# A change to a kernel

A Trainium2 kernel in raw Bass. Each change is traced through the code before it is run; then its result is given, and at the end why.

## The inputs

From the reference program:

~~~python
D_MODEL = 1024
BATCH = 1
SEQ = 512
DEPTH = 1
A_HEADS = 4
A_QK_DIM = 64
A_V_DIM = 128
A_WIDTH = A_HEADS * A_V_DIM
B_WIDTH = 512
B_CONV = 3
C_HEADDIM = 64
C_WIDTH = 512
C_HEADS = C_WIDTH // C_HEADDIM
C_GROUPS = 2
C_HPG = C_HEADS // C_GROUPS
C_STATE = 128
C_CONV = 4
C_CONV_CH = C_WIDTH + 2 * C_GROUPS * C_STATE
DT_MIN = 1e-3
DT_MAX = 1e-1
D_HEADS = 4
D_HEAD_DIM = 128
D_WIDTH = D_HEADS * D_HEAD_DIM
Q_BLOCK = 128
N_BRANCH = 4
BRANCH_WIDTH = 512
CHUNK = 64
D_FF = 2816
FFN_CONV = 3
EPS = 1e-6
NEG = -1e30
SPLITS = (A_HEADS * A_QK_DIM, A_HEADS * A_QK_DIM, A_WIDTH, A_WIDTH, A_HEADS, A_HEADS,
          B_WIDTH, B_WIDTH, B_WIDTH,
          C_WIDTH, C_CONV_CH, C_HEADS,
          D_WIDTH, D_WIDTH, D_WIDTH,
          N_BRANCH * D_MODEL)
P_IN = sum(SPLITS)
SPLIT_POINTS = tuple(int(v) for v in np.cumsum(SPLITS)[:-1])
kernel_name = 'hybrid_gated_mlstm_shortconv_ssd_stickbreak'
_drawn_inputs = setup_inputs
def setup_inputs(seed: int = 0) -> dict:
    key = jax.random.key(seed)
    ks = jax.random.split(key, 22)
    f32 = jnp.float32
    def nrm(k, shape, scale):
        return jax.random.normal(k, shape, f32) * scale
    def gain(k, shape):
        return 1.0 + 0.1 * jax.random.normal(k, shape, f32)
    dt0 = jnp.exp(jax.random.uniform(ks[9], (DEPTH, C_HEADS), f32, math.log(DT_MIN), math.log(DT_MAX)))
    return {
        'x': nrm(ks[0], (BATCH, SEQ, D_MODEL), 1.0),
        'mix_norm_g': gain(ks[1], (DEPTH, D_MODEL)),
        'w_in': nrm(ks[2], (DEPTH, D_MODEL, P_IN), D_MODEL ** -0.5),
        'a_igate_b': nrm(ks[3], (DEPTH, A_HEADS), 0.1),
        'a_fgate_b': jnp.linspace(3.0, 6.0, A_HEADS, dtype=f32)[None, :] + nrm(ks[4], (DEPTH, A_HEADS), 0.1),
        'a_norm_g': gain(ks[5], (DEPTH, A_WIDTH)),
        'b_conv_w': nrm(ks[6], (DEPTH, B_CONV, B_WIDTH), B_CONV ** -0.5),
        'c_conv_w': nrm(ks[7], (DEPTH, C_CONV, C_CONV_CH), C_CONV ** -0.5),
        'c_conv_b': nrm(ks[8], (DEPTH, C_CONV_CH), 0.02),
        'c_dt_bias': jnp.log(jnp.expm1(dt0)),
        'c_a_log': jnp.log(jax.random.uniform(ks[10], (DEPTH, C_HEADS), f32, 1.0, 16.0)),
        'c_d_skip': gain(ks[11], (DEPTH, C_HEADS)),
        'c_norm_g': gain(ks[12], (DEPTH, C_WIDTH)),
        'w_lift': nrm(ks[13], (DEPTH, N_BRANCH, BRANCH_WIDTH, D_MODEL), BRANCH_WIDTH ** -0.5),
        'w_out': nrm(ks[14], (DEPTH, D_MODEL, D_MODEL), D_MODEL ** -0.5),
        'ffn_norm_g': gain(ks[15], (DEPTH, D_MODEL)),
        'w_up': nrm(ks[16], (DEPTH, D_MODEL, 2 * D_FF), D_MODEL ** -0.5),
        'ffn_conv_w': nrm(ks[17], (DEPTH, FFN_CONV, 2 * D_FF), FFN_CONV ** -0.5),
        'ffn_conv_b': nrm(ks[18], (DEPTH, 2 * D_FF), 0.02),
        'w_down': nrm(ks[19], (DEPTH, D_FF, D_MODEL), D_FF ** -0.5),
        'final_norm_g': gain(ks[20], (D_MODEL,)),
    }
def setup_inputs(seed=0):
    import zlib
    import numpy as np
    out = dict(_drawn_inputs(seed))
    spreads = {}
    factors = {'a_igate_b': 8.0, 'c_conv_b': 5.022, 'ffn_conv_b': 4.88}
    for name, (base, spread) in spreads.items():
        noise = np.random.default_rng([zlib.crc32(name.encode()), seed]).standard_normal(out[name].shape)
        drawn = base * np.exp(spread * noise) if base else spread * noise
        out[name] = jnp.asarray(drawn.astype(out[name].dtype))
    for name, factor in factors.items():
        out[name] = (out[name] * factor).astype(out[name].dtype)
    return out
~~~

## The kernel

This version passes the check below. Parts that the changes do not touch are left out, as marked.

~~~python
from contextlib import ExitStack
import numpy as np
import concourse.bass as bass
from concourse import mybir
ALU = mybir.AluOpType
ACT = mybir.ActivationFunctionType
F32 = mybir.dt.float32
F32R = mybir.dt.float32r
P = 128
T = 512
D = 1024
KD = D // P
FF = 2816
NFF = FF // P
NB = T // P
BLK_W = [T - P * j for j in range(NB)]
BLK_O = [sum(BLK_W[:j]) for j in range(NB)]
PACK = sum(BLK_W)
EPS = 1e-6
NEG = -1e30
LINE = 512
NCOL = 4
SLICE = [(0, 256), (256, 512), (512, 1024)]
SLICE_OF = [0, 0, 1, 1, 2, 2, 2, 2]
A_HEADS, C_HEADS, D_HEADS = 4, 8, 4
A_SCALE = 64 ** -0.5
D_SCALE = 128 ** -0.5
U_DQ, U_DK, U_DV = 0, 4, 8
U_SMALL = 12
U_AQ, U_AK, U_AV, U_AO = 13, 15, 17, 21
U_XBC, U_GL_D, U_Z, U_B = 25, 33, 45, 49
U_GL_A, U_GL_B, U_GL_C = 61, 73, 85
U_OUT = 97
U_UP = U_OUT + KD
U_DOWN = U_UP + 2 * NFF
RING = 4
HALF = D // 2
N_PLAIN = 6
N_PAIR = (NFF - N_PLAIN) // 2
N_LOAD = U_DOWN + N_PLAIN
PRODUCTS = ("P1", "P5", "P6", "P3", "P7", "P2", "P4")
U_OF = {n: N_LOAD + 4 * q for q, n in enumerate(PRODUCTS)}
GL = {U_GL_D: 0, U_GL_A: 1, U_GL_B: 0, U_GL_C: 1}
D_AT = [12 + 4 * h for h in range(D_HEADS)]
A_AT = [33 + 4 * h for h in range(A_HEADS)]
A_PAIR = [A_AT[0], A_AT[2] - 1]
C_T = 52
C_AT = [C_T + 2 + 5 * (h // 2) + 2 * (h % 2) for h in range(C_HEADS)]
C_Y = [C_AT[2 * p + 1] + 2 for p in range(4)]
C_SQ = C_Y[3] + 2
V_MIX, V_FFN, V_FIN, V_AG = 0, 8, 16, 24
V_BCW, V_CCW, V_CCB, V_CNG, V_DSK = 28, 40, 72, 80, 84
V_FCW = 88
N_VEC = V_FCW + 4 * 2 * NFF
def front_tiles():
    made = {}
    for u in range(U_OUT):
        n, who = 1, "dve"
        if u in (U_DV, U_DV + 1, U_DV + 2, U_AV, U_AV + 2):
            n = 0
        elif u == U_DV + 3:
            n = 4
        elif u in (U_AV + 1, U_AV + 3):
            n = 2
        elif U_AO <= u < U_AO + 4 or U_Z <= u < U_Z + 4:
            who = "act"
        for g in GL:
# ... lines 68 to 71 left out
def build(nc, w_stream, w_quad, xT, vecs, rowsm, finrow, out_tok):
# ... lines 73 to 81 left out
    PEEL = 4
# ... lines 83 to 89 left out
    UPS = 2 * NFF - PEEL
    def gb(o):
        return (GB + X[1:] + X[:1])[bank_of[o]]
    ctx = ExitStack()
    base = 16512
    def at(name, shape, dt, offset):
        return nc.alloc_sbuf_tensor_at(name, shape, dt, offset=offset)
    class Map:
        def __init__(self, offset):
            self.at = offset
        def put(self, name, shape, dt=F32):
            size = 4 * int(np.prod(shape[1:]))
            t = at(name, shape, dt, self.at)
            self.at += (size + 31) // 32 * 32
            return t
    m = Map(base)
    raw = m.put("raw", [P, RING, 1024])
    w_hi = m.put("w_hi", [P, RING, 1024], F32R)
    w_lo = m.put("w_lo", [P, RING, 1024], F32R)
# ... lines 109 to 185 left out
    TURNED = g.at
    def quarter(name, dt=F32):
        return g.put(name, [P, N_PAIR, 2 * P], dt)
    A11_AT = g.at
    a11_hi, a11_lo = quarter("a11_hi", F32R), quarter("a11_lo", F32R)
    a12_hi, a12_lo = quarter("a12_hi", F32R), quarter("a12_lo", F32R)
    A22_AT = g.at
    a22, a5, s2, s4 = (quarter(n) for n in ("a22", "a5", "s2", "s4"))
    assert g.at <= Y1 - 3 * 4 * T
    g.at = Y1 - 3 * 4 * T
    f_sq = g.put("f_sq", [P, T])
    f_ac = g.put("f_ac", [P, T])
    f_rs = g.put("f_rs", [P, T])
    XN_LO = base + 3 * RING * 4096 + KD * 4 * T
    S3_AT = XN_LO + 4 * 4 * T
    s3 = at("s3", [P, N_PAIR, 2 * P], F32, S3_AT)
    QB = N_PAIR * 2 * P * 4
    def low(name, offset):
        return at(name, [P, N_PAIR, 2 * P], F32R, offset)
    h5, h2, h4, h3, h22 = (low(n, o) for n, o in (("h5", XN_LO), ("h2", F0 + 5 * 4 * T), ("h4", A11_AT),
                                                  ("h3", A11_AT + QB), ("h22", XN_LO)))
    l22, l5, l2, l4 = (low(n, A22_AT + q * QB) for q, n in enumerate(("l22", "l5", "l2", "l4")))
    l3 = low("l3", S3_AT)
    wr = at("wr", [P, RING, 1024], F32, Y1)
    wr2 = at("wr2", [P, RING, 1024], F32, F0 + 5 * 4 * T + QB)
    assert F0 + 5 * 4 * T + QB + 16384 <= A11_AT
    SPLIT = [(a5, h5, l5), (s2, h2, l2), (s4, h4, l4), (s3, h3, l3), (a22, h22, l22)]
    x1 = at("x1", [P, KD, T], F32, C0 + 5 * 4 * T)
    assert TURNED + KD * 4 * T <= C0 + 5 * 4 * T
    x2 = at("x2", [P, NB, D], F32, base + 3 * RING * 4096)
    fin_bc = at("fin_bc", [P, D], F32, F0 + 2 * 4 * T)
    x1_turned = at("x1_turned", [P, KD, T], F32, TURNED)
    xg, st = f_cv[:, 0, :, :], f_ac
    GB = [ctx.enter_context(nc.psum_tensor(f"gb{i}", [P, T], F32)) for i in range(4)]
    X = [ctx.enter_context(nc.psum_tensor(f"xb{i}", [P, T], F32)) for i in range(4)]
    DOWN_PS = X + [GB[(TILES0 + BANK0 + q) % 4] for q in range(4)]
    Q11, Q12, Q21, Q22 = range(4)
    PLAIN_ORDER = (0, 1, 4, 5, 2, 3, 6, 7)
    T_ADDS = [(Q12, "P5"), (Q22, "P6"), (Q12, "P7"), (Q21, "P4")]
    STAGE = [(t, j) for t in range(3) for j in range(RING)]
    for j in range(RING):
        STAGE += [(3, j), ("P2", j)]
    STAGE_AT = {item: N_LOAD + g for g, item in enumerate(STAGE)}
    B_PS, A_PS, C_PS = DOWN_PS[0:2], DOWN_PS[2:4], DOWN_PS[4:6]
    OPERAND = {"P1": (a11_hi, a11_lo, B_PS), "P5": (h5, l5, C_PS), "P6": (h2, l2, B_PS), "P3": (h4, l4, C_PS),
               "P7": (h3, l3, B_PS), "P2": (a12_hi, a12_lo, A_PS), "P4": (h22, l22, B_PS)}
    scr = nc.dram_tensor("scr_rows", [8, T], F32).ap()
    scr_x = nc.dram_tensor("scr_x", [T, D], F32).ap()
    scr_a = nc.dram_tensor("scr_a", [8, PACK], F32).ap()
    names = """raw0 raw1 raw2 raw3 x0 x1 x2 x3 x4 x5 x6 x7 head0_0 head1_0 head0_1 head1_1 head0_2 head1_2 head_hi head_lo vec_loaded vec_rest rsm_loaded built filled masks masks_r
        hi_ready lo_ready unit_done psum_read_dve psum_read_act act_own dve_own
        wr_in0 wr_in1 wr_in2 wr_in3 wr2_in0 wr2_in1 wr2_in2 wr2_in3
        xg_hi xg_ready n1_sqr n1_acc n1_sum n1_rstd n1_xn n1_hi xn_ready
        merged_put merged_hi merged_ready
        dv_done d_scores d_masked d_soft_in d_soft d_sp_hi d_sp_lo d_suffix d_expo d_weights d_out d_hi d_lo
        g_sel g_sum g_split g_log g_rows g_en g_trans g_cols rows_out a_out
        a_nm a_en a_arg a_dec a_scores a_shared a_kept a_w a_wsum a_whi a_wlo a_sqhi a_sqlo a_numden a_h a_sq a_sum a_rstd a_y a_hi a_lo
        b_hi b_lo x_tap z_made
        c_trans c_xdt c_cb c_cbm c_abc c_arg c_dec c_w c_y c_z c_sq c_acc c_sum c_rstd c_fin c_hi c_lo
        x_again x1_turned x1_out x1_back fin_loaded wo_hi wo_xg_ready wo_sq wo_acc n2_sum n2_rstd
        f_tap f_tap1 f_conv f_silu f_h f_hi f_lo f_a5 f_s2 f_a22 s_hi s_lo t_added s_read o_part o_half o_add0 o_add1 o_sq o_gain o_rstd o_fin0 o_fin1
        out_stored""".split()
    S = {n: ctx.enter_context(nc.semaphore(n)) for n in names}
    block = ctx.enter_context(nc.Block())
    def fh(h):
        return slice(h * HALF, h * HALF + HALF)
    def gain(v, k):
        return vec[:, v + k:v + k + 1]
    def mg(k):
        return (y_hi0[:, k, :], y_lo0[:, k, :]) if k < 4 else (xn_hi[:, k, :], xn_lo[:, k, :])
    def x1g(k):
        return (xn_hi[:, k, :], xn_lo[:, k, :]) if k < 4 else (y_hi1[:, k - 4, :], y_lo1[:, k - 4, :])
    def merged_at(s):
        return {U_GL_C + 4: (0, 1), U_GL_C + 7: (2, 3), U_OUT - 1: (4, 5), U_OUT: (6, 7)}.get(s, ())
    def blk(j):
        return slice(BLK_O[j], BLK_O[j] + BLK_W[j])
    def odd_scores(j):
        return (GB[3][:, :], X[3][:, 0:3 * P], X[2][:, 2 * P:T], X[3][:, 3 * P:T])[j]
    def even_scores(j):
        return (X[0][:, :], X[1][:, 0:3 * P], X[2][:, 0:2 * P], X[1][:, 3 * P:T])[j]
    def odd_kept(j):
        return sc_0[:, 0:T] if j == 0 else sc_0[:, T:T + BLK_W[1]] if j == 1 else \
            sc_1[:, BLK_O[j] - BLK_O[2]:BLK_O[j] - BLK_O[2] + BLK_W[j]]
    def diag(j):
        return slice(BLK_O[j], BLK_O[j] + P)
    @block.sync
    def _(sp):
        def head(u, n):
            c = slice(*SLICE[n])
            sp.dma_start(raw[:, u, c], w_stream[u][:, c]).then_inc(S[f"head{u}_{n}"], 16)
        head(0, 0)
        for k in range(KD):
            sp.dma_start(x_in[:, k, :], xT[:, k, :]).then_inc(S[f"x{k}"], 16)
            if k == 0:
                head(1, 0)
            elif k in (2, 3):
                head(0, k - 1)
                head(1, k - 1)
        for r in (2, 3):
            sp.dma_start(raw[:, r, :], w_stream[r]).then_inc(S[f"raw{r}"], 16)
        sp.dma_start(vec[:, V_BCW:], vecs[:, V_BCW:]).then_inc(S["vec_rest"], 16)
        with sp.Fori(1, N_LOAD // RING) as i:
            for r in range(RING):
                sp.wait_ge(S["lo_ready"], RING * i - RING + r + 1)
                sp.dma_start(raw[:, r, :], w_stream[RING * i + r]).then_inc(S[f"raw{r}"], 16)
        for u in range(N_LOAD // RING * RING, N_LOAD):
            sp.wait_ge(S["lo_ready"], u - RING + 1)
            sp.dma_start(raw[:, u % RING, :], w_stream[u]).then_inc(S[f"raw{u % RING}"], 16)
        sp.wait_ge(S["unit_done"], U_DOWN)
        for j in range(RING):
            sp.dma_start(wr[:, j, :], w_quad[Q11, j]).then_inc(S[f"wr_in{j}"], 16)
        def stage(item):
            at_ = STAGE_AT[item]
            if at_ < N_LOAD + RING:
                sp.wait_ge(S["lo_ready"], at_ - RING + 1)
            else:
                t, j = STAGE[at_ - RING - N_LOAD]
                if t == "P2":
                    sp.wait_ge(S["lo_ready"], U_OF["P2"] + j + 1)
                else:
                    sp.wait_ge(S["t_added"], RING * t + j + 1)
            q = Q21 if item[0] == "P2" else T_ADDS[item[0]][0]
            sp.dma_start(raw[:, at_ % RING, :], w_quad[q, item[1]]).then_inc(S[f"raw{at_ % RING}"], 16)
        for item in STAGE[0:RING]:
            stage(item)
        sp.wait_ge(S["unit_done"], U_DOWN + N_PLAIN)
        for j in range(RING):
            sp.dma_start(wr2[:, j, :], w_quad[Q22, j]).then_inc(S[f"wr2_in{j}"], 16)
        for item in STAGE[RING:]:
            stage(item)
        for tt in range(NB):
            sp.wait_ge(S["o_fin0"], tt + 1)
            sp.dma_start(out_tok[:, tt, fh(0)], x2[:, tt, fh(0)]).then_inc(S["out_stored"], 16)
            if tt < NB - 1:
                sp.wait_ge(S["o_fin1"], tt + 1)
                sp.dma_start(out_tok[:, tt, fh(1)], x2[:, tt, fh(1)]).then_inc(S["out_stored"], 16)
        sp.wait_ge(S["out_stored"], 16 * 2 * NB)
    @block.gpsimd
    def _(pool):
        pool.memset(ones[:], 1.0).then_inc(S["built"], 1)
        pool.memset(cst[:, 0:1], 1.0).then_inc(S["built"], 1)
        pool.memset(cst[:, 1:2], EPS).then_inc(S["built"], 1)
        pool.dma_start(rsm[:], rowsm).then_inc(S["rsm_loaded"], 16)
        pool.wait_ge(S["n1_rstd"], 1)
        for k in range(KD):
            pool.tensor_tensor(x_in[:, k, :], x_in[:, k, :], stg[:, 1, :], ALU.mult).then_inc(S["n1_xn"], 1)
        pool.memset(ident[:], 0.0).then_inc(S["filled"], 1)
        pool.memset(tri[:], 1.0).then_inc(S["filled"], 1)
        pool.memset(causal[:], 1.0).then_inc(S["filled"], 1)
        pool.wait_ge(S["filled"], 3)
        pool.affine_select(out=ident[:], in_=ident[:], compare_op=ALU.not_equal, fill=1.0, base=0,
                           pattern=[[-1, P]], channel_multiplier=1).then_inc(S["masks"], 1)
        pool.affine_select(out=tri[:], in_=tri[:], compare_op=ALU.is_ge, fill=0.0, base=0,
                           pattern=[[-1, P]], channel_multiplier=1).then_inc(S["masks"], 1)
        pool.affine_select(out=causal[:], in_=causal[:], compare_op=ALU.is_ge, fill=0.0, base=0,
                           pattern=[[1, P]], channel_multiplier=-1).then_inc(S["masks"], 1)
# ... lines 342 to 379 left out
    def _(pe):
        def gemm(out, r, c0, rhs, ks, kk0=0, kstep=1, first=True, last_=True):
            for n, k in enumerate(ks):
                lo, hi = c0 + n * P, c0 + n * P + P
                for q, (w, x) in enumerate(((w_hi, 0), (w_hi, 1), (w_lo, 0))):
                    ins = pe.matmul(out, w[:, r, lo:hi], rhs(k)[x], start=(first and n == 0 and q == 0),
                                    stop=(last_ and n == len(ks) - 1 and q == 2))
            return ins
        def xn(k):
            return xn_hi[:, k, :], xn_lo[:, k, :]
        def xg(k):
            return y_hi[k // 4][:, k % 4, :], y_lo[k // 4][:, k % 4, :]
        def bank_free(o):
            before = [p for p in range(o) if bank_of[p] == bank_of[o]]
            if before:
                who, n = order[before[-1]]
                pe.wait_ge(S[f"psum_read_{who}"], n)
        def unit(u):
            o = first_tile[u]
            n = made[u][0]
            pe.wait_ge(S["lo_ready"], u + 1)
            if U_DV <= u < U_DV + 4:
                part = u - U_DV
# ... lines 403 to 431 left out
            if gl and (u - gl[0]) % 3 == 2:
                s = GL[gl[0]]
                def yk(k):
                    return y_hi[s][:, k, :], y_lo[s][:, k, :]
                for q in range(2):
                    ins = gemm(gb(o + q)[:, :], u % RING, q * T, yk, range(4))
            elif u == U_SMALL:
                for n in range(KD // NCOL):
                    for c in range(NCOL):
# ... lines 441 to 451 left out
        def head(u, k, w, x, first, last_):
            return pe.matmul(GB[u][:, :], w[:, u, k * P:k * P + P], xg(k)[x], start=first, stop=last_)
        for k in range(KD):
# ... lines 455 to 459 left out
            for u in (0, 1):
                pe.wait_ge(*((S["lo_ready"], u + 1) if n == 2 else (S["head_lo"], 2 * n + u + 1)))
                head(u, k, w_lo, 0, False, False)
            pe.wait_ge(S["xg_ready"], k + 1)
# ... lines 464 to 466 left out
        for u in range(U_OUT):
# ... lines 468 to 477 left out
            if u == 3:
                pe.wait_ge(S["lo_ready"], u + 1)
                gemm(GB[u][:, :], u, 0, xg, range(4), last_=False)
                pe.wait_ge(S["n1_acc"], 1)
# ... lines 482 to 519 left out
            if u - 3 in D_AT:
# ... lines 521 to 524 left out
                for j in range(NB):
                    for jj in range(j, NB):
                        for part in (sp_hi, sp_lo):
                            ins = pe.matmul(X[j][:, P * (jj - j):BLK_W[j]], (tri_r if jj == j else ones_r)[:],
                                            part[:, blk(jj)], start=(jj == j and part is sp_hi),
                                            stop=(jj == NB - 1 and part is sp_lo), skip_group_check=True)
                    ins.then_inc(S["d_suffix"], 1)
            if u in A_PAIR:
# ... lines 533 to 602 left out
        for u in range(U_OUT, U_UP):
            pe.wait_ge(S["lo_ready"], u + 1)
            bank_free(first_tile[u])
            for k in range(KD):
# ... lines 607 to 610 left out
        for u in range(U_UP, U_UP + PEEL):
            pe.wait_ge(S["lo_ready"], u + 1)
            bank_free(first_tile[u])
            for k in range(KD):
# ... lines 615 to 621 left out
        with pe.Fori(0, UPS // 4) as i:
            for q in range(4):
                pe.wait_ge(S["lo_ready"], U_UP + PEEL + 4 * i + q + 1)
                pe.wait_ge(S["psum_read_dve"], DVE0 - 3 + 4 * i + q)
                ins = gemm(GB[(TILES0 + BANK0 + q) % 4][:, :], (U_UP + q) % RING, 0, x1g, range(KD))
                ins.then_inc(S["unit_done"], 1)
        def plain(k, n):
            tt, h = n // 2, n % 2
            for q, (x, w) in enumerate(((p_hi, w_hi), (p_hi, w_lo), (p_lo, w_hi))):
                ins = pe.matmul(DOWN_PS[n][:, :], x[:, k, tt * P:tt * P + P], w[:, (U_DOWN + k) % RING, fh(h)],
                                start=(k == 0 and q == 0), stop=(k == N_PLAIN - 1 and q == 2), skip_group_check=True)
            return ins
        for k in range(N_PLAIN):
            pe.wait_ge(S["lo_ready"], U_DOWN + k + 1)
            pe.wait_ge(S["f_lo"], k + 1)
            for n in PLAIN_ORDER:
# ... lines 638 to 643 left out
        def step(name, j, half, tau, first, last_):
            hi_, lo_, ps = OPERAND[name]
            r, p = (U_OF[name] + j) % RING, 2 * j + half
            for q, (x, w) in enumerate(((hi_, w_hi), (hi_, w_lo), (lo_, w_hi))):
                ins = pe.matmul(ps[tau][:, :], x[:, p, tau * P:tau * P + P], w[:, r, fh(half)],
                                start=(first and q == 0), stop=(last_ and q == 2), skip_group_check=True)
            return ins
        pe.wait_ge(S["f_lo"], NFF)
        for name in PRODUCTS:
            if name == "P1":
                pe.wait_ge(S["o_half"], 2)
            elif name == "P5":
                pe.wait_ge(S["o_half"], 4)
                pe.wait_ge(S["s_lo"], 2)
            elif name == "P6":
                pe.wait_ge(S["s_read"], 2)
                pe.wait_ge(S["s_lo"], 4)
            elif name == "P3":
                pe.wait_ge(S["s_read"], 4)
                pe.wait_ge(S["s_lo"], 6)
            elif name == "P7":
                pe.wait_ge(S["s_read"], 6)
                pe.wait_ge(S["s_lo"], 8)
            elif name == "P2":
                pe.wait_ge(S["o_half"], 6)
            else:
                pe.wait_ge(S["o_add1"], 4)
                pe.wait_ge(S["s_lo"], 10)
            fresh = name in ("P1", "P5", "P2")
            if name != "P4":
                for j in range(RING):
                    pe.wait_ge(S["lo_ready"], U_OF[name] + j + 1)
                    for half in range(2):
                        for tau in range(2):
                            ins = step(name, j, half, tau, fresh and j == 0 and half == 0, j == 3 and half == 1)
                    ins.then_inc(S["unit_done"], 1)
            else:
                for tau in range(2):
                    for j in range(RING):
                        if tau == 0:
                            pe.wait_ge(S["lo_ready"], U_OF[name] + j + 1)
                        for half in range(2):
                            ins = step(name, j, half, tau, False, j == 3 and half == 1)
                    ins.then_inc(S["o_part"], 1)
    @block.scalar
    def _(act):
        own = [0]
        EXP_LN, SIGMOID, SILU = "natural_log_exp_and_others", "sigmoid_and_others", "silu_and_others"
        loaded = [None]
        def table(name):
            if loaded[0] != name:
                act.preload_act_table_set(name)
                loaded[0] = name
        def link(ins):
            own[0] = own[0] + 1
            ins.then_inc(S["act_own"], 1)
            act.wait_ge(S["act_own"], own[0])
        def hi(u, r, rep, n=1024):
            act.wait_ge(S[f"raw{r}"], 16 * rep + (0 if r < 2 else 16))
            act.activation(w_hi[:, r, 0:n], raw[:, r, 0:n], ACT.Copy).then_inc(S["hi_ready"], 1)
        def rstd(out, summed, n):
            table(EXP_LN)
            link(act.activation(out, summed, ACT.Ln, bias=cst[:, 1:2], scale=1.0 / n))
            return act.activation(out, out, ACT.Exp, scale=-0.5)
        act.dma_start(vec[:, 0:V_BCW], vecs[:, 0:V_BCW]).then_inc(S["vec_loaded"], 16)
        table(EXP_LN)
        def head(u, n):
            c = slice(*SLICE[n])
            act.wait_ge(S[f"head{u}_{n}"], 16)
            act.activation(w_hi[:, u, c], raw[:, u, c], ACT.Copy)\
                .then_inc(S["hi_ready" if n == 2 else "head_hi"], 1)
        def square(k):
            act.activation(sq1[:, k, :], x_in[:, k, :], ACT.Square).then_inc(S["n1_sqr"], 1)
        head(0, 0)
        act.wait_ge(S["vec_loaded"], 16)
        for k in range(KD):
# ... lines 720 to 722 left out
            if k == 0:
                head(1, 0)
            elif k in (2, 3):
                head(0, k - 1)
                head(1, k - 1)
# ... lines 728 to 732 left out
        def evac(u):
# ... lines 734 to 737 left out
            if U_AO <= u < U_AO + 4:
                table(SIGMOID)
                act.activation(ao[:, u - U_AO, :], ps[:, :], ACT.Sigmoid).then_inc(S["psum_read_act"], 1)
            elif U_Z <= u < U_Z + 4:
                if u == U_Z:
                    act.wait_ge(S["a_scores"], 2)
                    act.wait_ge(S["a_w"], A_HEADS)
                table(SILU)
                act.activation(zy[:, u - U_Z, :], ps[:, :], ACT.Silu).then_inc(S["psum_read_act"], 1)
            elif U_XBC <= u < U_XBC + 8:
                c = u - U_XBC
                if c == 0:
# ... lines 750 to 762 left out
            for g in GL:
                if g <= u < g + 12 and (u - g) % 3 < 2:
# ... lines 765 to 769 left out
                    if 1 <= n < 5:
                        act.wait_ge(S["psum_read_dve"], order[first_tile[U_GL_D + 3 * (n - 1) + 2] + q][1])
                    elif n >= 5:
                        act.wait_ge(S["merged_put"], 2 * (n - 5) + q + 1)
                    act.activation(gate[:, q, :], ps[:, :], ACT.Sigmoid).then_inc(S["psum_read_act"], 1)
# ... lines 775 to 898 left out
        def turn_out(b):
            act.dma_start(scr_x.rearrange("(t j) (k a i) -> a j k t i", j=32, a=4, i=32)[b],
                          x1_turned[32 * b:32 * b + 32, :, :].rearrange("j k (t i) -> j k t i", i=32))\
                .then_inc(S["x1_out"], 16)
# ... lines 903 to 925 left out
        def hi_loop(u, r, i, n=1024):
            act.wait_ge(S["unit_done"], u + 1)
            hi(0, r, i, n)
        def up(i, q, p=None):
            side, half = q % 2, q // 2
            hi_loop(U_UP + PEEL + 4 * i + q, (U_UP + q) % RING, (U_UP + PEEL + q + RING) // RING + i)
# ... lines 932 to 935 left out
            if side == 1:
                act.wait_ge(S["f_conv"], tile)
                act.activation(f_si[:], f_cv[:, half, 0, :], ACT.Silu).then_inc(S["f_silu"], 1)
                act.wait_ge(S["f_h"], pair + 1)
                if p is None:
                    act.activation(p_hi[:, pair, :], f_cv[:, half, 1, :], ACT.Copy).then_inc(S["f_hi"], 1)
                else:
# ... lines 943 to 946 left out
        SOLO = (N_PLAIN - PEEL // 2) // 2
# ... lines 948 to 954 left out
        for u in range(U_DOWN, N_LOAD - RING):
            act.wait_ge(S["unit_done"], u + 1)
            hi(u + RING, u % RING, (u + RING) // RING)
        act.wait_ge(S["f_lo"], NFF)
        act.wait_ge(S["f_a22"], N_PAIR)
        def split_hi(n):
            x, high, _ = SPLIT[n]
            for e in range(2):
                act.activation(high[:, 4 * e:4 * e + 4, :], x[:, 4 * e:4 * e + 4, :], ACT.Copy).then_inc(S["s_hi"], 1)
        def hi_of(name, j):
            u = U_OF[name] + j
            act.wait_ge(S["unit_done"], u - RING + 1)
            if name == "P2":
                at_ = STAGE_AT["P2", j]
                act.wait_ge(S[f"raw{at_ % RING}"], 16 * (at_ // RING) + (0 if at_ % RING < 2 else 16))
                src = raw[:, at_ % RING, :]
            else:
                src = (wr2 if name in ("P3", "P7") else wr)[:, j, :]
                if name == "P1":
                    act.wait_ge(S[f"wr_in{j}"], 16)
                elif name == "P3":
                    act.wait_ge(S[f"wr2_in{j}"], 16)
                else:
                    act.wait_ge(S["t_added"], RING * [n for _, n in T_ADDS].index(name) + j + 1)
            act.activation(w_hi[:, u % RING, :], src, ACT.Copy).then_inc(S["hi_ready"], 1)
        def square_early(tt):
            act.wait_ge(S["o_add1"], tt + 1)
            act.activation(f_sq[:], x2[:, tt, fh(1)], ACT.Square, accum_out=st[:, 4 * tt:4 * tt + 1])\
                .then_inc(S["o_sq"], 1)
            own_sq[0] += 1
            act.wait_ge(S["o_sq"], own_sq[0])
            link(act.activation(st[:, 4 * tt + 2:4 * tt + 3], st[:, 4 * tt:4 * tt + 1], ACT.Identity,
                                bias=cst[:, 1:2], scale=1.0 / D))
        own_sq = [0]
        split_hi(0)
        for name in PRODUCTS:
            if name == "P5":
                split_hi(1)
            elif name == "P6":
                act.wait_ge(S["unit_done"], U_OF["P1"] + RING)
                split_hi(2)
            elif name == "P3":
                split_hi(3)
            elif name == "P2":
                act.wait_ge(S["unit_done"], U_OF["P5"] + RING)
                split_hi(4)
            for j in range(RING):
                hi_of(name, j)
            if name == "P2":
                square_early(0)
                square_early(1)
        table(EXP_LN)
        square_early(2)
        square_early(3)
        for tt in range(NB):
            act.wait_ge(S["o_add0"], tt + 1)
            act.activation(f_sq[:], x2[:, tt, fh(0)], ACT.Square, accum_out=st[:, 4 * tt + 1:4 * tt + 2])\
                .then_inc(S["o_sq"], 1)
            act.wait_ge(S["o_sq"], NB + tt + 1)
            link(act.activation(st[:, 4 * tt + 3:4 * tt + 4], st[:, 4 * tt + 1:4 * tt + 2], ACT.Ln,
                                bias=st[:, 4 * tt + 2:4 * tt + 3], scale=1.0 / D))
            act.activation(st[:, 4 * tt + 3:4 * tt + 4], st[:, 4 * tt + 3:4 * tt + 4], ACT.Exp, scale=-0.5)\
                .then_inc(S["o_rstd"], 1)
            act.wait_ge(S["o_rstd"], tt + 1)
            act.wait_ge(S["o_gain"], tt + 1)
            act.activation(x2[:, tt, fh(1)], xg[:, tt % 2, :], ACT.Identity, scale=st[:, 4 * tt + 3:4 * tt + 4])\
                .then_inc(S["o_fin1"], 1)
        act.wait_ge(S["o_fin1"], NB)
        act.dma_start(out_tok[:, NB - 1, fh(1)], x2[:, NB - 1, fh(1)]).then_inc(S["out_stored"], 16)
    @block.vector
    def _(dve):
        own = [0]
        def link(ins):
            own[0] = own[0] + 1
            ins.then_inc(S["dve_own"], 1)
            dve.wait_ge(S["dve_own"], own[0])
        def lo(u, r, n=1024):
            dve.wait_ge(S["hi_ready"], u + 1)
            dve.tensor_tensor(w_lo[:, r, 0:n], raw[:, r, 0:n], w_hi[:, r, 0:n].bitcast(F32), ALU.subtract)\
                .then_inc(S["lo_ready"], 1)
        def small_gain(u, r):
            dve.wait_ge(S["hi_ready"], u + 1)
            dve.tensor_tensor(w_small[:], raw[:, r, :].rearrange("p (k c) -> p k c", k=KD)[:, :, 0:P // NCOL],
                              vec[:, V_MIX:V_MIX + KD].unsqueeze(2).to_broadcast([P, KD, P // NCOL]), ALU.mult)\
                .then_inc(S["lo_ready"], 1)
        def split_lo(out, x, high):
            return dve.tensor_tensor(out, x, high.bitcast(F32), ALU.subtract)
        def split_gain(out, x, v, k, high):
            return dve.scalar_tensor_tensor(out=out, in0=x, scalar=gain(v, k), in1=high.bitcast(F32),
                                            op0=ALU.mult, op1=ALU.subtract)
        def head(u, n):
            c = slice(*SLICE[n])
            dve.wait_ge(*((S["hi_ready"], u + 1) if n == 2 else (S["head_hi"], 2 * n + u + 1)))
            dve.tensor_tensor(w_lo[:, u, c], raw[:, u, c], w_hi[:, u, c].bitcast(F32), ALU.subtract)\
                .then_inc(S["lo_ready" if n == 2 else "head_lo"], 1)
        head(0, 0)
        head(1, 0)
# ... lines 1052 to 1068 left out
        def evac(u):
# ... lines 1070 to 1074 left out
            def read(ins):
                ins.then_inc(S["psum_read_dve"], 1)
            if u < U_DK:
                if u == 0:
                    dve.wait_ge(S["n1_rstd"], 1)
                read(dve.scalar_tensor_tensor(out=dq[:, u, :], in0=ps[:, :], scalar=D_SCALE, in1=stg[:, 1, :],
                                              op0=ALU.mult, op1=ALU.mult))
            elif u < U_DV:
                read(dve.tensor_tensor(dk[:, u - U_DK, :], ps[:, :], stg[:, 1, :], ALU.mult))
            elif u < U_DV + 4:
                for tb in range(NB):
                    if tb < NB - 1:
# ... lines 1087 to 1089 left out
                    read(dve.tensor_copy(dv[:, tb, :], GB[tb][:, :]))
            elif U_AV <= u < U_AV + 4:
                c = (u - U_AV) // 2
                for q in range(2):
                    read(dve.tensor_copy(av[:, 2 * q:2 * q + 2, 256 * c:256 * c + 256],
                                         gb(o + q)[:, :].rearrange("p (b c) -> p b c", b=2)))
            elif u == U_SMALL:
                read(dve.tensor_copy(g_in[:], ps[:, :]))
            elif U_AQ <= u < U_AK:
                read(dve.tensor_scalar(aq[:, u - U_AQ, :], ps[:, :], A_SCALE, None, ALU.mult))
            elif U_AK <= u < U_AV:
                read(dve.tensor_copy(ak[:, u - U_AK, :], ps[:, :]))
            elif U_XBC <= u < U_XBC + 8:
                c = u - U_XBC
                if c == 0:
# ... lines 1105 to 1114 left out
                read(ins)
            elif U_B <= u < U_B + 12:
                c, what = (u - U_B) // 3, (u - U_B) % 3
                if what == 0:
                    if c == 0:
                        dve.wait_ge(S["a_numden"], 4)
                    read(dve.tensor_copy(stg[:, 0, :], ps[:, :]))
                elif what == 1:
                    if c == 0:
                        dve.wait_ge(S["a_sum"], 4)
# ... lines 1125 to 1130 left out
                    tap = V_BCW + 3 * c
                    link(dve.tensor_scalar(stg[:, 1, :], stg[:, 0, :], vec[:, tap + 2:tap + 3], None, ALU.mult))
                    for back in (1, 2):
                        link(dve.scalar_tensor_tensor(out=stg[:, 1, back:T], in0=stg[:, 0, 0:T - back],
# ... lines 1135 to 1157 left out
        for u in range(U_OUT):
            if u == U_DV + 3:
                evac(u)
            if u + RING == U_SMALL:
                small_gain(u + RING, u % RING)
            elif u < U_OUT - 1:
                lo(u + RING, u % RING)
            else:
                dve.wait_ge(S["unit_done"], u + 1)
            s = u + 1
            if s - 4 in D_AT:
                h = D_AT.index(s - 4)
                for j in range(NB):
                    dve.wait_ge(S["d_suffix"], NB * h + j + 1)
                    ins = dve.tensor_tensor(t0[:, blk(j)], t0[:, blk(j)], X[j][:, 0:BLK_W[j]], ALU.subtract)
                ins.then_inc(S["d_expo"], 1)
            if u != U_DV + 3:
# ... lines 1175 to 1209 left out
            if s == 14:
# ... lines 1211 to 1213 left out
                ps = GB[3]
                link(dve.tensor_scalar(g_i[:], ps[0:4, :], rsm[0:4, 0:1], None, ALU.add))
                link(dve.tensor_scalar(g_x[0:4, :], ps[32:36, :], rsm[0:4, 1:2], -1.0, ALU.add, ALU.mult))
                dve.tensor_scalar(g_x[32:40, :], ps[64:72, :], rsm[32:40, 1:2], None, ALU.add)\
                    .then_inc(S["g_split"], 1)
            if s == 15:
# ... lines 1220 to 1224 left out
            if s == 17:
                link(dve.tensor_tensor(g_row[0:4, :], g_i[:], g_b[0:4, :], ALU.add))
                link(dve.tensor_tensor_scan(g_i[:], g_row[0:4, :], g_row[0:4, :], 0.0, ALU.max, ALU.max))
                link(dve.tensor_scalar(g_b[32:40, :], g_sp[32:40, :], rsm[32:40, 3:4], -1.0, ALU.mult, ALU.mult))
                link(dve.tensor_scalar(g_nm[:, 0, :], g_i[:], -1.0, None, ALU.mult))
                link(dve.tensor_tensor(g_nm[:, 1, :], g_b[0:4, :], g_i[:], ALU.subtract))
                link(dve.tensor_copy(g_row[32:40, :], g_sp[32:40, :]))
            if s == 19:
# ... lines 1233 to 1333 left out
            if s in C_AT:
# ... lines 1335 to 1339 left out
                for j in range(NB):
                    dve.tensor_scalar(tt[:, blk(j)], abc[:, blk(j)], colT[:, j, 64 + h:65 + h], 0.0,
                                      ALU.subtract, ALU.min).then_inc(S["c_arg"], 1)
            if s - 1 in C_AT:
                h = C_AT.index(s - 1)
# ... lines 1345 to 1396 left out
        for q in range(PEEL):
# ... lines 1398 to 1413 left out
            if side == 1:
# ... lines 1415 to 1418 left out
                split_lo(p_lo[:, half, :], w, p_hi[:, half, :]).then_inc(S["f_lo"], 1)
        def up(i, q, p=None):
            side, half = q % 2, q // 2
            tile, pair = PEEL + 4 * i + q, PEEL // 2 + 2 * i + half
# ... lines 1423 to 1433 left out
            if side == 1:
# ... lines 1435 to 1437 left out
                dve.wait_ge(S["f_hi"], pair + 1)
                if p is None:
                    split_lo(p_lo[:, pair, :], w, p_hi[:, pair, :]).then_inc(S["f_lo"], 1)
                elif half == 0:
                    split_lo(a11_lo[:, p, :], w[:, 0:2 * P], a11_hi[:, p, :]).then_inc(S["f_lo"], 1)
                else:
                    dve.wait_ge(S["f_h"], pair + 1)
                    w0 = f_cv[:, 0, 1, :]
                    dve.tensor_tensor(a5[:, p, :], w[:, 2 * P:T], w0[:, 2 * P:T], ALU.subtract).then_inc(S["f_a5"], 1)
                    dve.tensor_tensor(s3[:, p, :], w0[:, 0:2 * P], w0[:, 2 * P:T], ALU.subtract)
                    dve.wait_ge(S["f_a5"], p + 1)
                    dve.scalar_tensor_tensor(out=s2[:, p, :], in0=a5[:, p, :], scalar=-1.0, in1=w0[:, 0:2 * P],
                                             op0=ALU.mult, op1=ALU.subtract).then_inc(S["f_s2"], 1)
                    split_lo(a12_lo[:, p, :], w[:, 0:2 * P], a12_hi[:, p, :])
                    dve.wait_ge(S["f_s2"], p + 1)
                    dve.scalar_tensor_tensor(out=s4[:, p, :], in0=w[:, 0:2 * P], scalar=-1.0, in1=s2[:, p, :],
                                             op0=ALU.mult, op1=ALU.subtract).then_inc(S["f_lo"], 1)
        SOLO = (N_PLAIN - PEEL // 2) // 2
        with dve.Fori(0, SOLO) as i:
            for q in range(4):
                up(i, q)
        dve.wait_ge(S["x1_out"], 16 * NB)
        with dve.Fori(0, N_PAIR) as p:
            for q in range(4):
                up(p + SOLO, q, p)
        for u in range(U_DOWN, N_LOAD - RING):
            lo(u + RING, u % RING)
        def split_low(n):
            x, high, low_ = SPLIT[n]
            for e in range(2):
                dve.wait_ge(S["s_hi"], 2 * n + e + 1)
                split_lo(low_[:, 4 * e:4 * e + 4, :], x[:, 4 * e:4 * e + 4, :], high[:, 4 * e:4 * e + 4, :])\
                    .then_inc(S["s_lo"], 1)
        def source(name, j):
            if name == "P2":
                return raw[:, STAGE_AT["P2", j] % RING, :]
            return (wr2 if name in ("P3", "P7") else wr)[:, j, :]
        def lo_of(name, j):
            u = U_OF[name] + j
            dve.wait_ge(S["hi_ready"], u + 1)
            dve.tensor_tensor(w_lo[:, u % RING, :], source(name, j), w_hi[:, u % RING, :].bitcast(F32), ALU.subtract)\
                .then_inc(S["lo_ready"], 1)
        def add(t, j):
            at_ = STAGE_AT[t, j]
            dve.wait_ge(S[f"raw{at_ % RING}"], 16 * (at_ // RING) + (0 if at_ % RING < 2 else 16))
            tile = source(T_ADDS[t][1], j)
            dve.wait_ge(S["t_added"], RING * t + j)
            dve.tensor_tensor(tile, tile, raw[:, at_ % RING, :], ALU.add).then_inc(S["t_added"], 1)
        def lows(name, t=None):
            if t is None:
                for j in range(RING):
                    lo_of(name, j)
                return
            add(t, 0)
            for j in range(RING):
                if j < RING - 1:
                    add(t, j + 1)
                lo_of(name, j)
        def take(n, tt, h, sign, sem):
            ps = DOWN_PS[n]
            dve.tensor_tensor(x2[:, tt, fh(h)], x2[:, tt, fh(h)], ps[:, :], sign).then_inc(S[sem], 1)
        def plain_read(m):
            n = PLAIN_ORDER[m]
            if m < 2 * NB - 1:
                dve.wait_ge(S["o_part"], m + 1)
            else:
                dve.wait_ge(S["unit_done"], U_DOWN + N_PLAIN)
            take(n, n // 2, n % 2, ALU.add, "o_half")
        def product_read(name, n0, tiles, h, sign, sem, sums):
            dve.wait_ge(S["unit_done"], U_OF[name] + RING)
            dve.wait_ge(*sums)
            for tau in range(2):
                take(n0 + tau, tiles[tau], h, sign, sem)
        def gained(tt):
            dve.wait_ge(S["o_add1"], tt + 1)
            if tt >= 2:
                dve.wait_ge(S["o_fin1"], tt - 1)
            dve.tensor_tensor(xg[:, tt % 2, :], x2[:, tt, fh(1)], fin_bc[:, fh(1)], ALU.mult).then_inc(S["o_gain"], 1)
        B0, A0_, C0_ = 0, 2, 4
        split_low(0)
        for j in range(RING - 1):
            lo_of("P1", j)
        dve.wait_ge(S["x1_back"], 16)
        for m in range(4):
            plain_read(m)
        lo_of("P1", RING - 1)
        for m in range(4, 2 * NB):
            plain_read(m)
        split_low(1)
        lows("P5", 0)
        product_read("P1", B0, (0, 1), 0, ALU.add, "s_read", (S["o_half"], 2 * NB))
        lows("P6", 1)
        split_low(2)
        product_read("P5", C0_, (2, 3), 1, ALU.subtract, "s_read", (S["s_read"], 2))
        lows("P3")
        split_low(3)
        product_read("P6", B0, (0, 1), 1, ALU.subtract, "s_read", (S["s_read"], 4))
        lows("P7", 2)
        product_read("P3", C0_, (0, 1), 1, ALU.subtract, "o_add1", (S["s_read"], 6))
        dve.wait_ge(S["fin_loaded"], 16)
        gained(0)
        gained(1)
        split_low(4)
        lows("P2", 3)
        product_read("P7", B0, (2, 3), 1, ALU.subtract, "o_add1", (S["o_add1"], 2))
        lows("P4")
        product_read("P2", A0_, (0, 1), 0, ALU.add, "o_add0", (S["o_add1"], 4))
        for tt in range(NB):
            if tt >= 2:
                gained(tt)
                dve.wait_ge(S["o_part"], 2 * NB - 1 + tt - 1)
                take(B0 + tt - 2, tt, 0, ALU.add, "o_add0")
            dve.wait_ge(S["o_rstd"], tt + 1)
            dve.scalar_tensor_tensor(out=x2[:, tt, fh(0)], in0=x2[:, tt, fh(0)], scalar=st[:, 4 * tt + 3:4 * tt + 4],
                                     in1=fin_bc[:, fh(0)], op0=ALU.mult, op1=ALU.mult).then_inc(S["o_fin0"], 1)
    ctx.close()
def lay_out(inputs):
    f = {k: np.asarray(v) for k, v in inputs.items()}
    w_in = f["w_in"][0]
    def slabs(w):
        k, n = w.shape
        return np.ascontiguousarray(w.reshape(k // P, P, n).transpose(1, 0, 2)).reshape(P, -1)
    c = np.cumsum([0, 256, 256, 512, 512, 4, 4, 512, 512, 512, 512, 1024, 8, 512, 512, 512, 4096])
    (aq, ak, av, ao, ai, af, bb, bc, bx, cz, cx, cdt, sq, sk, sv, gt) = [w_in[:, c[n]:c[n + 1]] for n in range(16)]
    stream = np.zeros((N_LOAD, P, 1024), np.float32)
    def put(u, w, width=P):
        for n in range(w.shape[1] // width):
            stream[u + n] = slabs(w[:, n * width:(n + 1) * width])
    def put_tokens(u, w):
        for n in range(2):
            s = slabs(w[:, 256 * n:256 * n + 256])
            stream[u + 2 * n], stream[u + 2 * n + 1] = s[:, :1024], s[:, 1024:]
    put(U_DQ, sq); put(U_DK, sk);
    for n in range(4):
        stream[U_DV + n] = slabs(sv[256 * n:256 * n + 256])
    small = np.zeros((D, P), np.float32)
    small[:, 0:4], small[:, 4:8], small[:, 8:16] = ai, af, cdt
    stream[U_SMALL] = slabs(small)
    put(U_AQ, aq); put(U_AK, ak); put_tokens(U_AV, av); put(U_AO, ao)
    put(U_Z, cz); put(U_XBC, cx)
    for n in range(4):
        for q, w in enumerate((bc, bx, bb)):
            stream[U_B + 3 * n + q] = slabs(w[:, n * P:n * P + P])
# ... lines 1581 to 1600 left out
    def cols(v):
        v = v.reshape(-1, v.shape[-1] // P, P)
        return v.transpose(2, 1, 0)
# ... lines 1604 to 1625 left out
def kernel(**inputs):
    import concourse.bacc as bacc
    from concourse.bass_utils import run_bass_kernel_spmd
    nc = bacc.Bacc("TRN2", target_bir_lowering=False, num_devices=1)
    arrays = lay_out(inputs)
    aps = [nc.dram_tensor(n, a.shape, mybir.dt.from_np(a.dtype), kind="ExternalInput").ap()
           for n, a in arrays.items()]
    out = nc.dram_tensor("out_tok", (P, NB, D), F32, kind="ExternalOutput").ap()
    build(nc, *aps, out)
    r = run_bass_kernel_spmd(nc, [arrays], core_ids=[0])
    got = r.results[0]["out_tok"]
    return np.ascontiguousarray(got.transpose(1, 0, 2)).reshape(1, T, D)
~~~

## The check

Each version is built for the chip and then run in the instruction-level simulator with its race detector on. The run must end, and the outputs must be finite and agree with the reference within bounds. A version can fail by a data race, a semaphore race, a deadlock, NaN or inf, wrong values, a read of memory that it has not written, or a refusal by the build. The simulator fills memory that was never written with NaN and refuses most reads of bytes that still belong to an earlier tile. The race detector takes semaphore waits and drains, with what follows from them, as order. Queue order serves between TensorE's matmuls and transposes, except in the row-tile case below; on another engine it does not order a compute instruction's write after an earlier compute instruction's read, whatever the distance. It also counts as data races, when nothing orders them, two engines on one PSUM bank and 32-partition quadrant, reads included; two matmuls from different row tiles of one tiling mode into one bank and quadrant; and two Pool instructions in which different Q7 cores both read or both write the same 16 partitions, the cores being counted from each operand's start partition. A wait on an engine's compute instruction covers its earlier compute instructions. Most reads of SBUF or PSUM bytes last written under another tensor's name are refused, padding included.

## Change 1, to the kernel above

~~~diff
--- before.py
+++ after.py
@@ -222,9 +222,7 @@
     Q11, Q12, Q21, Q22 = range(4)
     PLAIN_ORDER = (0, 1, 4, 5, 2, 3, 6, 7)
     T_ADDS = [(Q12, "P5"), (Q22, "P6"), (Q12, "P7"), (Q21, "P4")]
-    STAGE = [(t, j) for t in range(3) for j in range(RING)]
-    for j in range(RING):
-        STAGE += [(3, j), ("P2", j)]
+    STAGE = [(t, j) for t in (0, 1, 2, "P2") for j in range(RING)]
     STAGE_AT = {item: N_LOAD + g for g, item in enumerate(STAGE)}
     B_PS, A_PS, C_PS = DOWN_PS[0:2], DOWN_PS[2:4], DOWN_PS[4:6]
     OPERAND = {"P1": (a11_hi, a11_lo, B_PS), "P5": (h5, l5, C_PS), "P6": (h2, l2, B_PS), "P3": (h4, l4, C_PS),
@@ -300,10 +298,7 @@
                 sp.wait_ge(S["lo_ready"], at_ - RING + 1)
             else:
                 t, j = STAGE[at_ - RING - N_LOAD]
-                if t == "P2":
-                    sp.wait_ge(S["lo_ready"], U_OF["P2"] + j + 1)
-                else:
-                    sp.wait_ge(S["t_added"], RING * t + j + 1)
+                sp.wait_ge(S["t_added"], RING * t + j + 1)
             q = Q21 if item[0] == "P2" else T_ADDS[item[0]][0]
             sp.dma_start(raw[:, at_ % RING, :], w_quad[q, item[1]]).then_inc(S[f"raw{at_ % RING}"], 16)
         for item in STAGE[0:RING]:
@@ -987,15 +982,13 @@
                                 bias=cst[:, 1:2], scale=1.0 / D))
         own_sq = [0]
         split_hi(0)
+        split_hi(1)
         for name in PRODUCTS:
-            if name == "P5":
-                split_hi(1)
-            elif name == "P6":
+            if name == "P6":
                 act.wait_ge(S["unit_done"], U_OF["P1"] + RING)
                 split_hi(2)
             elif name == "P3":
                 split_hi(3)
-            elif name == "P2":
                 act.wait_ge(S["unit_done"], U_OF["P5"] + RING)
                 split_hi(4)
             for j in range(RING):
@@ -1478,21 +1471,14 @@
             dve.tensor_tensor(w_lo[:, u % RING, :], source(name, j), w_hi[:, u % RING, :].bitcast(F32), ALU.subtract)\
                 .then_inc(S["lo_ready"], 1)
         def add(t, j):
-            at_ = STAGE_AT[t, j]
-            dve.wait_ge(S[f"raw{at_ % RING}"], 16 * (at_ // RING) + (0 if at_ % RING < 2 else 16))
+            if t < 3:
+                at_ = STAGE_AT[t, j]
+                dve.wait_ge(S[f"raw{at_ % RING}"], 16 * (at_ // RING) + (0 if at_ % RING < 2 else 16))
+            else:
+                at_ = STAGE_AT["P2", j]
             tile = source(T_ADDS[t][1], j)
             dve.wait_ge(S["t_added"], RING * t + j)
             dve.tensor_tensor(tile, tile, raw[:, at_ % RING, :], ALU.add).then_inc(S["t_added"], 1)
-        def lows(name, t=None):
-            if t is None:
-                for j in range(RING):
-                    lo_of(name, j)
-                return
-            add(t, 0)
-            for j in range(RING):
-                if j < RING - 1:
-                    add(t, j + 1)
-                lo_of(name, j)
         def take(n, tt, h, sign, sem):
             ps = DOWN_PS[n]
             dve.tensor_tensor(x2[:, tt, fh(h)], x2[:, tt, fh(h)], ps[:, :], sign).then_inc(S[sem], 1)
@@ -1515,33 +1501,58 @@
             dve.tensor_tensor(xg[:, tt % 2, :], x2[:, tt, fh(1)], fin_bc[:, fh(1)], ALU.mult).then_inc(S["o_gain"], 1)
         B0, A0_, C0_ = 0, 2, 4
         split_low(0)
+        split_low(1)
         for j in range(RING - 1):
             lo_of("P1", j)
+            add(0, j)
         dve.wait_ge(S["x1_back"], 16)
         for m in range(4):
             plain_read(m)
-        lo_of("P1", RING - 1)
+        lo_of("P1", 3)
+        add(0, 3)
         for m in range(4, 2 * NB):
             plain_read(m)
-        split_low(1)
-        lows("P5", 0)
+        for j in range(RING - 1):
+            lo_of("P5", j)
+            add(1, j)
         product_read("P1", B0, (0, 1), 0, ALU.add, "s_read", (S["o_half"], 2 * NB))
-        lows("P6", 1)
+        lo_of("P5", 3)
+        add(1, 3)
         split_low(2)
+        for j in range(RING - 1):
+            lo_of("P6", j)
         product_read("P5", C0_, (2, 3), 1, ALU.subtract, "s_read", (S["s_read"], 2))
-        lows("P3")
+        lo_of("P6", 3)
         split_low(3)
+        split_low(4)
+        for j in range(RING - 1):
+            lo_of("P3", j)
+            add(2, j)
         product_read("P6", B0, (0, 1), 1, ALU.subtract, "s_read", (S["s_read"], 4))
-        lows("P7", 2)
+        lo_of("P3", 3)
+        add(2, 3)
+        lo_of("P7", 0)
+        lo_of("P7", 1)
+        lo_of("P7", 2)
         product_read("P3", C0_, (0, 1), 1, ALU.subtract, "o_add1", (S["s_read"], 6))
+        lo_of("P7", 3)
+        lo_of("P2", 0)
+        add(3, 0)
+        lo_of("P2", 1)
+        add(3, 1)
+        lo_of("P2", 2)
+        add(3, 2)
+        product_read("P7", B0, (2, 3), 1, ALU.subtract, "o_add1", (S["o_add1"], 2))
+        lo_of("P2", 3)
+        add(3, 3)
         dve.wait_ge(S["fin_loaded"], 16)
+        lo_of("P4", 0)
+        lo_of("P4", 1)
         gained(0)
         gained(1)
-        split_low(4)
-        lows("P2", 3)
-        product_read("P7", B0, (2, 3), 1, ALU.subtract, "o_add1", (S["o_add1"], 2))
-        lows("P4")
+        lo_of("P4", 2)
         product_read("P2", A0_, (0, 1), 0, ALU.add, "o_add0", (S["o_add1"], 4))
+        lo_of("P4", 3)
         for tt in range(NB):
             if tt >= 2:
                 gained(tt)
~~~

### Trace

1. The hunks, in order.
   - `STAGE` shrinks from 20 to 16 items. The `(3, j)` loads go, and `("P2", j)` moves to `STAGE_AT` 167..170 (raw slots 3,0,1,2).
   - SP `stage`: one `t_added` wait replaces the P2 branch on `lo_ready`.
   - ACT: `split_hi(1)` moves ahead of every `hi_of("P1", j)`. `split_hi(4)` moves from P2 to P3, with its `unit_done` wait.
   - DVE `add`: t = 3 reads the P2 raw slot without its own raw wait. `lows` is removed.
   - DVE body: `lo_of`, `add`, `split_low`, the product reads and `gained` are interleaved anew.

2. Constants: U_UP = 105, U_DOWN = 149, N_LOAD = 155. `U_OF` is P1 155, P5 159, P6 163, P3 167, P7 171, P2 175, P4 179. P1 uses ring slots 3,0,1,2.

3. Do the SP waits still protect raw? For (0,0), at_ = 155 and the wait is `lo_ready` 152, so unit 151, the slot's previous tenant, is consumed. For (1,0), at_ = 159, the previous item is (0,0) and the wait is `t_added` 1. For ("P2",3), at_ = 170, the previous item is (2,3) and the wait is `t_added` 12. `t` is always an integer in that branch, since the last index used is STAGE[11]. Sound.

4. Is raw filled before P2 and add(3, j) read it? ACT `hi_of("P2", 0)` waits raw3 for 16*41+16 = 672. `lo_of("P2", 0)` waits `hi_ready` 176, and add(3,0) follows it on DVE. Both operations need Q21, so one load serves both, and the missing raw wait is carried by `hi_ready`.

5. Do the sums and splits still reach PE in number? PE asks `s_lo` 2, 4, 6, 8, 10 for P5, P6, P3, P7, P4. DVE issues `split_low` 0,1 first, then 2, then 3,4, matching ACT's order 0,1,2,3,4. `split_hi(4)` writes h22 over h5 at XN_LO after `unit_done` 163, when P5's matmuls are finished. DVE needs only `s_hi` 10 there, after `product_read("P5")` has already waited for 163. No cycle shows.

6. Moved `split_hi(1)`: `SPLIT[1] = (s2, h2, l2)`, so ACT writes h2 at `F0 + 5 * 4 * T`, 8192 bytes per partition. Who used those bytes, and what ordered the write before? Formerly `split_hi(1)` stood under `name == "P5"`, after four `hi_of("P1", j)`. Their waits are `act.wait_ge(S["unit_done"], u - RING + 1)` = 152, 153, 154, 155. The last one means all six plain units of PE are complete.

7. Now ACT's last waits before `split_hi(1)` are:
   - `unit_done` 150 and 151, in the loop over u = 149 and 150 (`range(U_DOWN, N_LOAD - RING)`);
   - `f_lo` >= 22 and `f_a22` >= 8, both DVE progress.
   
   None says that PE has finished plain k = 2..5.

8. Does h2 lie on what the plain matmuls read? The allocations of `f_cv`, `f_si`, `p_hi` and `p_lo` are left out. The printed lines bound them. `f_cv[:, half, 0, :]` with `half` in 0..1 is four T-wide rows, and `f_si` is one, which makes five rows of 2048 bytes: the offset `F0 + 5*4*T`. `fin_bc` at `F0 + 2*4*T` agrees with the second half of `f_cv`. Then `p_hi` and `p_lo`, six rows each, take 2*6*2048 = 24576 bytes. The assert `F0 + 5 * 4 * T + QB + 16384 <= A11_AT` spans exactly 8192 + 16384 = 24576. SP also loads `wr2`, the upper 16384 of that span, only after `unit_done >= U_DOWN + N_PLAIN`. The printed evidence places h2 on `p_hi[:, 0:4, :]`.

9. Run it. `split_hi(1)` e = 0 writes the bytes of p_hi rows 0,1 and e = 1 those of rows 2,3. Plain k = 0 and 1 are done at `unit_done` 151. Plain k = 2 and 3 read `x[:, k, tt * P:tt * P + P]` from `p_hi` and only complete at 152 and 153. ACT gets from 151 through `split_hi(0)` to `split_hi(1)` without another PE wait. So the write to h2 and PE's reads of p_hi[2] and p_hi[3] have no order. The move dropped the wait that held them apart.

10. The DVE side: does `lo_of("P1", j)` followed at once by `add(0, j)` hold? `lo_of` reads wr[:, j, :] and `add` writes it in place. For j = 1, `add` waits raw0 at 16*39 = 624, whose DMA needed only `lo_ready` 153, and `t_added` 1. That value is given by add(0,0), issued before `lo_of("P1", 1)`. Neither wait covers the read of wr[:, 1, :] one instruction earlier.

11. ACT's read of the same slot is covered by `hi_ready`, but DVE's own read is not. Under the check, queue order on DVE does not order a write after an earlier read. The Trainium skill's VectorE page likewise says that the drain between Vector instructions is no visibility fence, though its measurements are of a read after a write. `lo_of("P5", 1)` and `add(1, 1)` repeat the pattern: the wait is `t_added` 5, from add(1,0), before that `lo_of`.

12. In the old `lows`, `add(1, 0)` waited `t_added` 4, from add(0,3), which was issued after `lo_of("P5", 0)` and `lo_of("P5", 1)`. That self-wait ordered the slot it overwrote. The very first add(0,0) waited for its raw slot and for `t_added` 0 only; among the printed lines, what ordered it after `lo_of("P1", 0)` does not show. This weakens the certainty of step 10 for j = 0, not for the newly adjacent pairs.

13. Remaining places. add(3, j) writes wr[j] after P6's reads, with many self-waits between: `s_read` 4, for one, follows all P5-era and most P6-era work. `x2` chains keep their `sums` waits: P7 waits `o_add1` 2 and P2 waits `o_add1` 4. `gained(0)` waits `o_add1` 1. No shortfall there.

14. Weighing: no deadlock and no build refusal appear, and the arithmetic is the same. Two unordered pairs remain: ACT's h2 against PE's reads of p_hi, and DVE's adds to wr and wr2 against the `lo_of` reads just before. Overwritten p_hi could also surface as a refused read under another name, but the missing order exists on every schedule. The forecast is a data race.

Verdict before the run: it fails with a data race (chance of passing: 7 in 100).

### Result

The version read memory that it had not written, or went out of bounds.

~~~text
RuntimeError: Attempt to read data for sbuf tensor p_hi_109 (id: 66) accessed memory that's potentially conflicting with
  - h2_124 (line 96, 
~~~

## Trying a fix

Step 9 found it. The message's p_hi_109 is the tensor read and h2_124 the conflicting writer; the rest is cut. The moved `split_hi(1)` needs `unit_done` 155 before it. Steps 10 and 11 name a suspected second slip, so `add` gets a wait on `lo_ready` for its tile's reader.

~~~diff
--- before.py
+++ after.py
@@ -983,4 +983,5 @@
         own_sq = [0]
         split_hi(0)
+        act.wait_ge(S["unit_done"], U_DOWN + N_PLAIN)
         split_hi(1)
         for name in PRODUCTS:
@@ -1479,4 +1480,5 @@
             tile = source(T_ADDS[t][1], j)
             dve.wait_ge(S["t_added"], RING * t + j)
+            dve.wait_ge(S["lo_ready"], U_OF[("P1", "P5", "P3", "P6")[t]] + j + 1)
             dve.tensor_tensor(tile, tile, raw[:, at_ % RING, :], ALU.add).then_inc(S["t_added"], 1)
         def take(n, tt, h, sign, sem):
~~~

At `unit_done` 155 every plain matmul has read `p_hi`, so h2 may take its bytes. PE needs only `lo_ready` 155 for that, already issued, so no cycle appears. In `add`, each awaited `lo_of` stands earlier in DVE's order, so its count is reachable, and it covers the last DVE read of the tile. The remaining risk is a left-out PE wait or a later fault that the refused read hid. Chance of passing: 88 in 100.

The patched version passed the check.

The run confirms that the fault is gone; it was not on a chip. The patch cures it, but gives up the overlap of `split_hi(1)` and P1's first copies with the last plain units. By step 8's layout, inferred because the allocations are left out, h2 spans four `p_hi` rows, so `unit_done` 153 would do. "PE needs only `lo_ready` 155" is false: the plain loop also waits for `f_lo`, already at 22. No run tested the `lo_ready` wait alone.

## Why change 1 failed

The deciding rule is in the task's check: most reads of bytes last written under another tensor's name are refused. Before the change, the waits of the four `hi_of("P1", j)` calls kept ACT's `h2` write behind the plain units. A chip would be harmed as well. By the Trainium skill's overview, engines run in parallel and are ordered only by semaphores, so PE could multiply by `h2` values (not run).

The trace in hindsight. Steps 6 to 9 found the cause, though step 7 called `f_a22` DVE progress, which no printed line shows. Step 14 went wrong in the ranking. It named the outcome, "Overwritten p_hi could also surface as a refused read under another name", and then chose the race because "the missing order exists on every schedule". The check refuses such a read during the run. ACT has only `split_hi(0)`'s two activations left after its waits, while each plain unit of PE takes 24 matmuls, so the write would likely come first.

Steps 10 to 12 called `lo_of("P1", j)` followed by `add(0, j)` a race. No run bears that out: the failing run stopped on `p_hi`, and the patched version has the extra wait. The first kernel passed although its `add(0, 0)` had no printed wait tied to `lo_of("P1", 0)`. Step 12 saw this and let it weaken only j = 0; it should have lowered the certainty for the other pairs too.

To carry over. When a write into a reused region moves earlier on its engine, list the waits it moves past and compare the semaphore value still guaranteed with the last reader of the old tensor. If the overwrite can land before that read, expect this check either to refuse the read by tensor name, as here, or to report a data race.
